# A change to a kernel

A Trainium2 kernel in raw Bass. Each change is traced through the code before it is run; then its result is given, and at the end why.

## The inputs

From the reference program:

~~~python
D_MODEL = 1024
BATCH = 1
SEQ = 512
DEPTH = 2
CONV_WIDTH = 3
A_WIDTH = D_MODEL // 2
A_HEADS = 8
B_WIDTH = D_MODEL // 2
POOL_WINDOWS = (2, 4, 8, 16)
N_POOL_GROUPS = len(POOL_WINDOWS)
POOL_GROUP = B_WIDTH // N_POOL_GROUPS
EVEN_IN = 3 * A_WIDTH + B_WIDTH
HEAD_DIM = 64
N_HEADS = D_MODEL // HEAD_DIM
DILATED_PAIRS = ((128, 1), (512, 4), (2048, 16))
N_REL_BUCKETS = 32
REL_MAX_DISTANCE = 2048
D_FF = 2816
EPS = 1e-6
MASK_VALUE = -1e30
N_EVEN = (DEPTH + 1) // 2
N_ODD = DEPTH // 2
kernel_name = "hybrid_conv_pool_dilated_attn_trunk"
_drawn_inputs = setup_inputs
def setup_inputs(seed: int = 0) -> dict:
    key = jax.random.key(seed)
    ks = jax.random.split(key, 20)
    f32 = jnp.float32
    def nrm(k, shape, scale):
        return jax.random.normal(k, shape, f32) * scale
    return {
        "x": nrm(ks[0], (BATCH, SEQ, D_MODEL), 1.0),
        "rel_bias": nrm(ks[1], (N_REL_BUCKETS, N_HEADS), 0.5),
        "even_norm": 1.0 + nrm(ks[2], (N_EVEN, D_MODEL), 0.02),
        "even_w_in": nrm(ks[3], (N_EVEN, D_MODEL, EVEN_IN), D_MODEL ** -0.5),
        "even_conv_w": nrm(ks[4], (N_EVEN, CONV_WIDTH, A_WIDTH), CONV_WIDTH ** -0.5),
        "even_pool_w": nrm(ks[5], (N_EVEN, N_POOL_GROUPS, POOL_GROUP, POOL_GROUP), POOL_GROUP ** -0.5),
        "even_pool_scale": 1.0 + nrm(ks[6], (N_EVEN, B_WIDTH), 0.02),
        "even_w_out": nrm(ks[7], (N_EVEN, D_MODEL, D_MODEL), D_MODEL ** -0.5),
        "odd_norm": 1.0 + nrm(ks[8], (N_ODD, D_MODEL), 0.02),
        "odd_w_qkv": nrm(ks[9], (N_ODD, D_MODEL, 3 * D_MODEL), D_MODEL ** -0.5),
        "odd_q_norm": 1.0 + nrm(ks[10], (N_ODD, HEAD_DIM), 0.02),
        "odd_k_norm": 1.0 + nrm(ks[11], (N_ODD, HEAD_DIM), 0.02),
        "odd_w_o": nrm(ks[12], (N_ODD, D_MODEL, D_MODEL), D_MODEL ** -0.5),
        "ffn_norm": 1.0 + nrm(ks[13], (DEPTH, D_MODEL), 0.02),
        "ffn_w_up": nrm(ks[14], (DEPTH, D_MODEL, 2 * D_FF), D_MODEL ** -0.5),
        "ffn_conv_w": nrm(ks[15], (DEPTH, CONV_WIDTH, 2 * D_FF), CONV_WIDTH ** -0.5),
        "ffn_conv_b": nrm(ks[16], (DEPTH, 2 * D_FF), 0.02),
        "ffn_w_down": nrm(ks[17], (DEPTH, D_FF, D_MODEL), D_FF ** -0.5),
    }
def setup_inputs(seed=0):
    import zlib
    import numpy as np
    out = dict(_drawn_inputs(seed))
    spreads = {}
    factors = {'even_pool_scale': 5.192,
     'odd_norm': 8.0,
     'odd_q_norm': 8.0,
     'odd_k_norm': 8.0,
     'ffn_norm': 3.309,
     'ffn_conv_b': 3.44}
    for name, (base, spread) in spreads.items():
        noise = np.random.default_rng([zlib.crc32(name.encode()), seed]).standard_normal(out[name].shape)
        drawn = base * np.exp(spread * noise) if base else spread * noise
        out[name] = __import__('jax').numpy.asarray(drawn.astype(out[name].dtype))
    for name, factor in factors.items():
        out[name] = (out[name] * factor).astype(out[name].dtype)
    return out
~~~

## The kernel

This version passes the check below. Parts that the changes do not touch are left out, as marked.

~~~python
from contextlib import ExitStack
import math
import numpy as np
import concourse.bass as bass
from concourse import mybir
F32 = mybir.dt.float32
F32R = mybir.dt.float32r
I32 = mybir.dt.int32
ALU = mybir.AluOpType
ACT = mybir.ActivationFunctionType
P = 128
SEQ = 512
D = 1024
KT = D // P
TB = SEQ // P
D_FF = 2816
FT = D_FF // P
A_WIDTH = D // 2
GROUPS = A_WIDTH // P
POOL_WINDOWS = (2, 4, 8, 16)
PAD = max(POOL_WINDOWS)
TAPS = 3
HEAD = 64
PAIRS = D // (2 * HEAD)
DILATED = ((128, 1), (512, 4), (2048, 16))
BUCKETS = 32
REL_MAX = 2048
EPS = 1e-6
MASKED = -1e30
NVEC = SEQ + 2 * P
RING = 4
SLOT = KT * P
DOWN_SPLIT = (6, 6, 5, 5)
assert sum(DOWN_SPLIT) == FT
FULL = (SLOT,) * RING
DOWN = tuple(n * P for n in DOWN_SPLIT)
QKV = (SLOT, SLOT, SLOT // 2, SLOT // 2)
U_IN = 0
U_OUT = U_IN + 4 * GROUPS
U_UP0 = U_OUT + KT
U_DOWN0 = U_UP0 + 2 * FT
U_QKV = U_DOWN0 + 4 * KT
U_WO = U_QKV + 4 * PAIRS
U_UP1 = U_WO + KT
U_DOWN1 = U_UP1 + 2 * FT
UNITS = U_DOWN1 + 4 * KT
assert all(u % RING == 0 for u in (U_OUT, U_UP0, U_DOWN0, U_QKV, U_WO, U_UP1, U_DOWN1, UNITS))
C_GAIN = 0
C_QK = C_GAIN + 4 * KT
C_CONVA = C_QK + 2
C_PSCALE = C_CONVA + TAPS * GROUPS
C_FFN = C_PSCALE + GROUPS
C_ONE = C_FFN + 2 * FT * 8
C_HEAD = C_ONE + 1
C_INV = C_HEAD + 2
C_IDENT = C_INV + GROUPS * PAD
NPAR = C_IDENT + P
MIX = 0
POOLED = 8
POOLW = 12
QT = 8
KTILE = 12
KREST = ((8, 9), (14, 15))
VT = 10
PT = 16
VW = 4 * HEAD
SCORES = sum(P * (b + 1) for b in range(TB))
PACK = [(3, 0, 512), (2, 512, 384), (0, 896, 128), (1, 1024, 256)]
MAGIC = float(0x5F3759DF)
WARM = 3
def relative_bucket(dist):
    exact = BUCKETS // 2
    if dist < exact:
        return dist
    large = exact + int(math.log(dist / exact) / math.log(REL_MAX / exact) * (BUCKETS - exact))
    return min(large, BUCKETS - 1)
def shape_constants():
    onehot = np.zeros((BUCKETS, NVEC), np.float32)
    count = np.full((2 * PAIRS, NVEC), MASKED, np.float32)
    for y in range(P - 1, P - 1 + SEQ):
        dist = y - (P - 1)
        n = sum(dist % dil == 0 and dist <= window for window, dil in DILATED)
        if n:
            onehot[relative_bucket(dist), y] = 1.0
            count[:, y] = math.log(n)
    return onehot, count
class Steps:
    def __init__(self, eng, sem):
        self.eng, self.sem, self.base, self.n = eng, sem, 0, 0
    def link(self, instruction):
        self.n += 1
        instruction.then_inc(self.sem, 1)
        self.eng.wait_ge(self.sem, self.base + self.n)
    def loop(self, i, first, per):
        self.before = self.base + self.n
        self.base, self.n, self.per = self.before + (i - first) * per, 0, per
    def end(self, rounds):
        assert self.n == self.per, (self.n, self.per)
        self.base, self.n = self.before + rounds * self.per, 0
def trunk(nc, xt, params, onehot, count, rel, poolw, w_in, w_out, w_up, w_down, w_qkv, w_o, out):
    bias_rows = nc.dram_tensor("bias_rows", [2 * PAIRS, NVEC], F32, kind="Internal").ap()
    with ExitStack() as ctx:
        def sb(name, shape, dt=F32):
            return ctx.enter_context(nc.sbuf_tensor(name, shape, dt))
        def sem(name):
            return ctx.enter_context(nc.semaphore(name))
# ... lines 107 to 117 left out
        rstd = sb("rstd", [P, SEQ])
        acc = sb("acc", [P, SEQ])
        sq = sb("sq", [P, SEQ])
        small = sb("small", [P, 5, 16])
        guess = sb("guess", [P, 16], I32)
# ... lines 123 to 125 left out
        def tiles(sizes):
            at, views = 0, []
            for n in sizes:
                views.append(work[:, at:at + n])
                at += n
            assert at <= 6200
            return views
# ... lines 133 to 137 left out
        toep = [t0, t1]
        left_over = sq[:]
        oh_sb, cnt_sb, rel_sb = tiles([NVEC, NVEC, 2 * PAIRS])
        bv_sb = sb("bv_sb", [P, NVEC])
        sq_first = [sq[:], pooled, cs, pin[:, 0:SEQ]]
        nmax = sb("nmax", [P, TB])
        gate = sb("gate", [P, 1])
# ... lines 145 to 147 left out
        bank = [ctx.enter_context(nc.psum_tensor(f"bank{b}", [P, SEQ], F32)) for b in range(4)]
        spt = ctx.enter_context(nc.psum_tensor("spt", [P, 3 * SEQ], F32))
        obank = ctx.enter_context(nc.psum_tensor("obank", [P, SEQ], F32))
# ... lines 151 to 172 left out
        s_sq = sem("s_sq")
        s_acc = sem("s_acc")
        s_ms = sem("s_ms")
        s_rn = sem("s_rn")
        s_bc = sem("s_bc")
# ... lines 178 to 223 left out
        s_of = sem("s_of")
        s_ol = sem("s_ol")
        s_kept = sem("s_kept")
        s_wo0 = sem("s_wo0")
        s_store = sem("s_store")
        def col(c):
            return par[:, bass.ds(c, 1)] if not isinstance(c, int) else par[:, c:c + 1]
        def tile(buf, k):
            if isinstance(k, int):
                return buf[:, k, :]
            return buf[:, bass.ds(k, 1), :].rearrange("p a t -> p (a t)")
        def plain(ap):
            return ap.bitcast(F32)
        ident = par[:, C_IDENT:C_IDENT + P]
        def half(h):
            return slice(h * HEAD, (h + 1) * HEAD)
        def spread(view, dims):
            return bass.AP(tensor=view.tensor, offset=view.offset, ap=[view.ap[0]] + dims)
        bhf = bh[:, :, :].rearrange("p a t -> p (a t)")
        blf = bl[:, :, :].rearrange("p a t -> p (a t)")
        def v_tile(parity):
            at = VT * SEQ + parity * TB * VW
            return blf[:, at:at + TB * VW]
        def v_heads(parity, lo):
            start, step = (HEAD, HEAD) if lo else (0, 3 * HEAD)
            return spread(v_tile(parity)[:, start:start + 1], [[VW, TB], [step, 2], [1, HEAD]])
        assert VT * SEQ + 2 * TB * VW <= PT * SEQ and PT * SEQ + SCORES <= FT * SEQ
        assert QT + 4 <= KTILE and KTILE + 4 <= PT
        assert all(MIX + PAIRS <= k < VT or VT + TB <= k < PT for pair in KREST for k in pair)
        pth = bhf[:, PT * SEQ:PT * SEQ + SCORES]
        ptl = blf[:, PT * SEQ:PT * SEQ + SCORES]
        block = ctx.enter_context(nc.Block())
        @block.sync
        def _(sp):
            def load(u, s, dst, src, first=False):
                if not first:
                    sp.wait_ge(s_lo, u - RING + 1)
                sp.dma_start(dst, src).then_inc(s_raw[s], 16)
            def pick(w, i):
                return w[bass.ds(i, 1)].rearrange("a p n -> (a p) n")
            def x_load(n):
                sp.dma_start(x[:, 2 * n:2 * n + 2, :], xt[:, 2 * n:2 * n + 2, :]).then_inc(s_xin[n], 16)
# ... lines 266 to 275 left out
            load(3, 3, raw[3][:], w_in[3], True)
            for dst, src in ((oh_sb[0:BUCKETS, :], onehot), (cnt_sb[0:2 * PAIRS, :], count),
                             (rel_sb[0:BUCKETS, :], rel)):
                sp.dma_start(dst, src).then_inc(s_setup, 16)
# ... lines 280 to 284 left out
            def residual_loads(base, w):
                with sp.Fori(0, KT // RING) as i:
                    for s in range(RING):
                        load(base + i * 4 + s, s, raw[s][:], pick(w, i * 4 + s))
            def ffn_loads(layer, up, down):
                with sp.Fori(0, FT // 2) as i:
                    for s in range(RING):
                        load(up + i * 4 + s, s, raw[s][:], pick(w_up, i * 4 + (layer * 2 * FT + s)))
                with sp.Fori(0, KT) as i:
                    at = 0
                    for s, n in enumerate(DOWN_SPLIT):
                        load(down + i * 4 + s, s, raw[s][:, 0:n * P],
                             pick(w_down[:, :, at * P:(at + n) * P], i + layer * KT))
                        at += n
            residual_loads(U_OUT, w_out)
            ffn_loads(0, U_UP0, U_DOWN0)
            with sp.Fori(0, PAIRS) as i:
                for s, (at, n) in enumerate(((0, SLOT), (SLOT, SLOT), (2 * SLOT, SLOT // 2),
                                             (2 * SLOT + SLOT // 2, SLOT // 2))):
                    load(U_QKV + i * 4 + s, s, raw[s][:, 0:n], pick(w_qkv[:, :, at:at + n], i))
            residual_loads(U_WO, w_o)
            ffn_loads(1, U_UP1, U_DOWN1)
# ... lines 307 to 311 left out
        def _(pool):
            def rest(u, s, n=SLOT):
                pool.wait_ge(s_hi, u + 1)
                nc.gpsimd.tensor_tensor(wl[s][:, 0:n], raw[s][:, 0:n], plain(wh[s][:, 0:n]),
                                        ALU.subtract).then_inc(s_lo, 1)
            def rests(first, end, sizes):
                with pool.Fori(0, (end - first) // RING) as i:
                    for s in range(RING):
                        rest(i * RING + (first + s), s, sizes[s])
# ... lines 321 to 327 left out
            rests(RING, U_DOWN0, FULL)
            rests(U_DOWN0, U_QKV, DOWN)
            rests(U_QKV, U_WO, QKV)
            rests(U_WO, U_DOWN1, FULL)
            rests(U_DOWN1, UNITS, DOWN)
        @block.scalar
        def _(act):
            def round_unit(q, s, first=False, n=SLOT):
                act.wait_ge(s_raw[s], (q + 1) * 16)
                if not first:
                    act.wait_ge(s_unit, q * RING + (s - RING + 1))
                nc.scalar.activation(wh[s][:, 0:n], raw[s][:, 0:n], ACT.Copy).then_inc(s_hi, 1)
            def ahead(base, i, j, sizes=FULL):
                s = (j + 3) % RING
                round_unit(base // RING + i + (j + 3) // RING, s, n=sizes[s])
            def round_first(k):
                act.wait_ge(s_xin[k // 2], 16)
                nc.scalar.activation(xh[:, k, :], x[:, k, :], ACT.Copy, scale=col(C_GAIN + k)).then_inc(s_xh, 1)
            def square_first(k):
                if k >= len(sq_first):
                    act.wait_ge(s_acc, k - len(sq_first) + 2)
                nc.scalar.activation(sq_first[k % len(sq_first)], x[:, k, :], ACT.Square).then_inc(s_sq, 1)
            def prep(norm, k):
                act.wait_ge(s_x, k + ((norm - 1) * KT + 1))
                act.wait_ge(s_acc, k + (norm * (KT + 1) + 1))
                nc.scalar.activation(tile(xh, k), tile(x, k), ACT.Copy,
                                     scale=col(k + (C_GAIN + norm * KT))).then_inc(s_xh, 1)
                nc.scalar.activation(sq[:], tile(x, k), ACT.Square).then_inc(s_sq, 1)
            def keep_rstd(norm):
                act.wait_ge(s_bc, norm + 1)
                nc.scalar.activation(rstd[:], nbank, ACT.Copy).then_inc(s_rstd, 1)
# ... lines 359 to 380 left out
            for g in range(GROUPS):
                if g == 0:
                    keep_rstd(0)
                else:
                    ahead(U_IN, g, 0)
                ahead(U_IN, g, 1)
                act.wait_ge(s_zc, g + 1)
                nc.scalar.activation(cv, zc[:, 2:], ACT.Copy,
                                     scale=col(C_CONVA + TAPS * g + 2)).then_inc(s_cv, 1)
                ahead(U_IN, g, 2)
                act.wait_ge(s_ya, g + 1)
                nc.scalar.activation(bh[:, MIX + g, :], ya, ACT.Copy).then_inc(s_yah, 1)
                ahead(U_IN, g, 3)
                act.wait_ge(s_pd, g + 1)
                nc.scalar.activation(bh[:, POOLED + g, :], pooled, ACT.Copy).then_inc(s_pdh, 1)
                if g == 0:
                    act.wait_ge(s_bv, 1)
                    act.dma_start(bias_rows, bv_sb[0:2 * PAIRS, :]).then_inc(s_rows, 16)
            for g in range(GROUPS):
                act.wait_ge(s_yb, g + 1)
                nc.scalar.activation(bh[:, MIX + GROUPS + g, :], bank[g][:], ACT.Copy,
                                     scale=col(C_PSCALE + g)).then_inc(s_ybh, 1)
            def residual(norm, base):
                steps = range(KT) if norm == 1 else (None, 2, 3, 4, None, 5, 6, 7)
                for n, m in enumerate(steps):
                    if m is not None:
                        ahead(base, m // RING, m % RING)
                    if n:
                        prep(norm, n - 1)
                prep(norm, KT - 1)
            def ffn(layer, up, down):
                keep = 2 * layer + 1
                def hidden(i, j, first=False):
                    f = i * 2 + (layer * FT + j)
                    c = C_FFN + layer * FT * 8 + j * 8
                    ahead(up, i, 2 * j)
                    if first:
                        keep_rstd(keep)
                    act.wait_ge(s_z, f * 2 + 1)
                    if not first:
                        act.wait_ge(s_silu, f)
                    nc.scalar.activation(ug, zg[j][:, 2:], ACT.Identity, bias=col(i * 16 + (c + 3)),
                                         scale=col(i * 16 + (c + 2))).then_inc(s_id, 1)
                    ahead(up, i, 2 * j + 1)
                    act.wait_ge(s_z, f * 2 + 2)
                    nc.scalar.activation(uu[j], zu[j][:, 2:], ACT.Identity, bias=col(i * 16 + (c + 7)),
                                         scale=col(i * 16 + (c + 6))).then_inc(s_id, 1)
                    if not first:
                        act.wait_ge(s_h, f)
                        nc.scalar.activation(tile(bh, i * 2 + (j - 1)), hf, ACT.Copy).then_inc(s_hh, 1)
                    act.wait_ge(s_t0, f * 2 + 1)
                    nc.scalar.activation(sg, ug, ACT.Silu).then_inc(s_silu, 1)
                hidden(0, 0, True)
                hidden(0, 1)
                with act.Fori(1, FT // 2) as i:
                    hidden(i, 0)
                    hidden(i, 1)
                ahead(down, 0, 0, DOWN)
                act.wait_ge(s_h, (layer + 1) * FT)
                nc.scalar.activation(bh[:, FT - 1, :], hf, ACT.Copy).then_inc(s_hh, 1)
                for s in range(1, RING):
                    ahead(down, 0, s, DOWN)
                with act.Fori(1, KT - 1) as n:
                    ahead(down, n, 0, DOWN)
                    if layer == 0:
                        prep(2, n - 1)
                    for s in range(1, RING):
                        ahead(down, n, s, DOWN)
                ahead(down, KT - 1, 0, DOWN)
                if layer == 0:
                    prep(2, KT - 2)
                    for s in range(1, RING):
                        ahead(down, KT - 1, s, QKV)
                    prep(2, KT - 1)
            residual(1, U_OUT)
            ffn(0, U_UP0, U_DOWN0)
            def stage(p, parity, qkv=True, a=True, b=True):
                if b:
                    round_pt((p - 2) * 2 + 1)
                    if not isinstance(p, int) or p <= PAIRS:
                        round_output(p - 2, 0)
                if a:
                    ahead(U_QKV, p - 1, 3, QKV if qkv else FULL)
                if isinstance(p, int) and p == PAIRS:
                    ahead(U_WO, 0, 0)
                if qkv:
                    if isinstance(p, int) and p == 0:
                        round_unit(U_QKV // RING, 3, n=SLOT // 2)
                        keep_rstd(2)
                    else:
                        ahead(U_QKV, p, 0, QKV)
                    squares(p, 0, parity)
                if b:
                    round_output(p - 2, 1)
                if a:
                    exponentials((p - 1) * 2, 0, p - 1)
                    act.wait_ge(s_vt, p)
                    nc.scalar.activation(v_heads(1 - parity, lo=False),
                                         mbank[:].rearrange("q (b h c) -> q b h c", b=TB, h=2),
                                         ACT.Copy).then_inc(s_vh, 1)
                if qkv:
                    ahead(U_QKV, p, 1)
                    squares(p, 1, parity)
                if a:
                    round_pt((p - 1) * 2)
                if isinstance(p, int) and p == PAIRS:
                    keep_w_o()
                if qkv:
                    ahead(U_QKV, p, 2)
                    act.wait_ge(s_qn, p * 2 + 1)
                    for h in range(2):
                        rows = half(h)
                        nc.scalar.activation(bh[rows, QT + 2 * parity + h, :], qg[rows, :],
                                             ACT.Copy).then_inc(s_qh, 1)
                if a:
                    exponentials((p - 1) * 2 + 1, 1, p - 1)
                if isinstance(p, int) and p == PAIRS:
                    round_output(p - 1, 0)
                    ahead(U_WO, 0, 1)
                if qkv:
                    act.wait_ge(s_qn, p * 2 + 2)
                    for h in range(2):
                        for copy in (h, 1 - h):
                            nc.scalar.activation(bh[half(copy), KTILE + 2 * parity + h, :],
                                                 kg[half(h), :], ACT.Copy).then_inc(s_kh, 1)
            def keep_w_o():
                act.wait_ge(s_lo, U_WO + 1)
                at = slice((KT - 1) * P, KT * P)
                nc.scalar.activation(kept_h[:], plain(wh[0][:, at]), ACT.Copy).then_inc(s_kept, 1)
                nc.scalar.activation(kept_l[:], plain(wl[0][:, at]), ACT.Copy).then_inc(s_kept, 1)
            def round_output(pair, h):
                rows = half(h)
                act.wait_ge(s_pv, pair * 2 + (h + 1))
                nc.scalar.activation(tile(bh, pair + MIX)[rows, :], obank[rows, :],
                                     ACT.Copy).then_inc(s_oh, 1)
            def squares(p, which, parity):
                act.wait_ge(s_unit, p * 4 + (U_QKV + which + 1))
                if not (isinstance(p, int) and p == 0):
                    act.wait_ge(s_st, p)
                nc.scalar.activation((sqq, sqk)[which], bank[which][:], ACT.Square).then_inc(s_qs, 1)
                if not (isinstance(p, int) and p == 0):
                    act.wait_ge(s_ql, p * 4 + (2 * which - 2))
                gain = gqs[:] if which == 0 else col(C_QK + 1)
                nc.scalar.activation((qg, kg)[which], bank[which][:], ACT.Copy,
                                     scale=gain).then_inc(s_qs, 1)
            def exponentials(head, h, pair):
                for n, (b, at, w) in enumerate(PACK):
                    act.wait_ge(s_neg, head * 4 + (n + 1))
                    nc.scalar.activation(sc[:, at:at + w], sc[:, at:at + w], ACT.Exp,
                                         bias=nmax[:, b:b + 1], scale=-1.0,
                                         accum_out=den[:, b:b + 1]).then_inc(s_e, 1)
                if not isinstance(pair, int) or pair < PAIRS - 1:
                    bias_load(h, pair + 1)
            def bias_load(h, pair):
                row = bias_rows[bass.ds(pair * 2 + h, 1), 0:1] if not isinstance(pair, int) else \
                    bias_rows[2 * pair + h:2 * pair + h + 1, 0:1]
                src = bass.AP(tensor=row.tensor, offset=row.offset, ap=[[1, P], [1, SEQ]])
                act.dma_start(toep[h], src).then_inc(s_t[h], 16)
            def round_pt(head):
                act.wait_ge(s_pt, head + 1)
                for at, end in ((0, SEQ), (SEQ, SCORES)):
                    nc.scalar.activation(pth[:, at:end], spt[:, at:end], ACT.Copy).then_inc(s_pth, 1)
            nc.scalar.activation(spare[:], gqs[:], ACT.Exp)
            act.wait_ge(s_rows, 16)
            for h in range(2):
                bias_load(h, 0)
            stage(0, 0, a=False, b=False)
            stage(1, 1, b=False)
            with act.Fori(1, PAIRS // 2) as i:
                stage(i * 2, 0)
                stage(i * 2 + 1, 1)
            stage(PAIRS, 0, qkv=False)
            stage(PAIRS + 1, 1, qkv=False, a=False)
            residual(3, U_WO)
            ffn(1, U_UP1, U_DOWN1)
        @block.vector
        def _(dve):
            steps = Steps(dve, s_small)
            link = steps.link
            def rsqrt(width, finish):
                v, half, t = (small[:, n, 0:width] for n in range(3))
                y = small[:, 4, 0:width]
                g = guess[:, 0:width]
                link(nc.vector.tensor_scalar(g, v.bitcast(I32), -0.5, MAGIC, ALU.mult, ALU.add))
                link(nc.vector.tensor_scalar(half, v, -0.5, None, ALU.mult))
                last = g.bitcast(F32)
                for n in range(3):
                    link(nc.vector.tensor_tensor(t, last, last, ALU.mult))
                    link(nc.vector.tensor_tensor(t, t, half, ALU.mult))
                    if n < 2:
                        link(nc.vector.scalar_tensor_tensor(y, t, 1.5, last, ALU.add, ALU.mult))
                    last = y
                finish(t, y)
            def clear_acc():
                nc.vector.memset(acc[:], 0.0).then_inc(s_acc, 1)
            def prep(norm, k):
                rest_x(norm, k)
                add_squares(norm, k, sq[:])
            def rest_x(norm, k):
                dve.wait_ge(s_xh, k + (norm * KT + 1))
                nc.vector.scalar_tensor_tensor(tile(xl, k), tile(x, k), col(k + (C_GAIN + norm * KT)),
                                               plain(tile(xh, k)), ALU.mult, ALU.subtract).then_inc(s_xl, 1)
            def add_squares(norm, k, squares):
                dve.wait_ge(s_sq, k + (norm * KT + 1))
                dve.wait_ge(s_acc, k + (norm * (KT + 1) + 1))
                nc.vector.tensor_tensor(acc[:], acc[:], squares, ALU.add).then_inc(s_acc, 1)
            def norm_rsqrt(norm):
                dve.wait_ge(s_ms, norm + 1)
                link(nc.vector.tensor_scalar(small[:, 0, 0:TB], nbank[:, 0:TB], EPS, None, ALU.add))
                if norm == 2:
                    link(nc.vector.tensor_scalar(epsv[:], small[:, 0, 0:TB], EPS, None, ALU.mult))
                rsqrt(TB, lambda t, y: nc.vector.scalar_tensor_tensor(
                    small[:, 3, 0:TB], t, 1.5, y, ALU.add, ALU.mult).then_inc(s_rn, 1))
            def rest_half(u):
                first = slice(0, SLOT // 2)
                nc.vector.tensor_tensor(wl[u][:, first], raw[u][:, first], plain(wh[u][:, first]),
                                        ALU.subtract).then_inc(s_lo_a, 1)
            link(nc.vector.memset(gate[:], 0.0))
            clear_acc()
            dve.wait_ge(s_par, 16)
            link(nc.vector.tensor_scalar(gqs[:], col(C_QK), HEAD ** -0.5, None, ALU.mult))
            rest_x(0, 0)
            dve.wait_ge(s_hi_a, 1)
            rest_half(0)
            for k in range(1, 4):
                rest_x(0, k)
            dve.wait_ge(s_hi, 2)
            rest_half(1)
            for k in range(4, KT):
                rest_x(0, k)
            dve.wait_ge(s_warm, 1)
            for k in range(KT):
                add_squares(0, k, sq_first[k % len(sq_first)])
            norm_rsqrt(0)
            dve.wait_ge(s_setup, 48)
            dve.wait_ge(s_bvmm, 2)
            heads = 2 * PAIRS
            link(nc.vector.tensor_tensor(bv_sb[0:heads, 0:SEQ], obank[0:heads, :],
                                         cnt_sb[0:heads, 0:SEQ], ALU.add))
            nc.vector.tensor_tensor(bv_sb[0:heads, SEQ:NVEC], rbank[0][0:heads, 0:NVEC - SEQ],
                                    cnt_sb[0:heads, SEQ:NVEC], ALU.add).then_inc(s_bv, 1)
            link(nc.vector.memset(zc[:, 0:2], 0.0))
            for buf in (pin, pa, pb):
                link(nc.vector.memset(buf[:, 0:PAD], 0.0))
            dve.wait_ge(s_pwh, 1)
            nc.vector.tensor_tensor(bl[:, POOLW, :], poolraw, plain(bh[:, POOLW, :]),
                                    ALU.subtract).then_inc(s_pwl, 1)
            dve.wait_ge(s_rstd, 1)
            for g in range(GROUPS):
                def scaled(dst, j):
                    dve.wait_ge(s_unit, U_IN + 4 * g + j + 1)
                    return nc.vector.tensor_tensor(dst, bank[j][:], rstd[:], ALU.mult)
                scaled(hs, 0).then_inc(s_inev, 1)
                scaled(cs, 1).then_inc(s_inev, 1)
                dve.wait_ge(s_inev, 4 * g + 2)
                nc.vector.tensor_tensor(zc[:, 2:], hs, cs, ALU.mult).then_inc(s_zc, 1)
                dve.wait_ge(s_cv, g + 1)
                for tap in (1, 0):
                    link(nc.vector.scalar_tensor_tensor(cv, zc[:, tap:tap + SEQ], col(C_CONVA + TAPS * g + tap),
                                                        cv, ALU.mult, ALU.add))
                scaled(cs, 2).then_inc(s_inev, 1)
                dve.wait_ge(s_inev, 4 * g + 3)
                nc.vector.tensor_tensor(ya, cs, cv, ALU.mult).then_inc(s_ya, 1)
                dve.wait_ge(s_yah, g + 1)
                nc.vector.tensor_tensor(bl[:, MIX + g, :], ya, plain(bh[:, MIX + g, :]),
                                        ALU.subtract).then_inc(s_yal, 1)
                scaled(pin[:, PAD:], 3).then_inc(s_inev, 1)
                dve.wait_ge(s_inev, 4 * g + 4)
                src, n = pin, 1
                for step in range(g + 1):
                    dst = (pa, pb)[step % 2]
                    link(nc.vector.tensor_tensor(dst[:, PAD:], src[:, PAD:], src[:, PAD - n:PAD - n + SEQ], ALU.add))
                    src, n = dst, 2 * n
                assert n == POOL_WINDOWS[g]
                link(nc.vector.scalar_tensor_tensor(pooled, src[:, PAD:], 1.0 / n, pin[:, PAD:],
                                                    ALU.mult, ALU.subtract))
                inv = par[:, C_INV + g * PAD:C_INV + (g + 1) * PAD]
                link(nc.vector.tensor_tensor(small[:, 0, :], src[:, PAD:2 * PAD], inv, ALU.mult))
                nc.vector.tensor_tensor(pooled[:, 0:PAD], small[:, 0, :], pin[:, PAD:2 * PAD],
                                        ALU.subtract).then_inc(s_pd, 1)
                dve.wait_ge(s_pdh, g + 1)
                nc.vector.tensor_tensor(bl[:, POOLED + g, :], pooled, plain(bh[:, POOLED + g, :]),
                                        ALU.subtract).then_inc(s_pdl, 1)
            for g in range(GROUPS):
                dve.wait_ge(s_ybh, g + 1)
                nc.vector.scalar_tensor_tensor(bl[:, MIX + GROUPS + g, :], bank[g][:], col(C_PSCALE + g),
                                               plain(bh[:, MIX + GROUPS + g, :]),
                                               ALU.mult, ALU.subtract).then_inc(s_ybl, 1)
            def add_residual(n, used, block_bank, done=s_unit):
                dve.wait_ge(done, used)
                nc.vector.tensor_tensor(tile(x, n), block_bank, tile(x, n), ALU.add).then_inc(s_x, 1)
            def start_norm(norm):
                dve.wait_ge(s_ms, norm)
                clear_acc()
            def residual(phase, base):
                start_norm(phase + 1)
                for n in range(KT):
                    early = phase == 2 and n < RING
                    if early and n == 0:
                        add_residual(n, 1, bank[n][:], s_wo0)
                    else:
                        add_residual(n, base + n + 1, bank[n][:] if early else rbank[n % 2])
                    if n:
                        prep(phase + 1, n - 1)
                prep(phase + 1, KT - 1)
                norm_rsqrt(phase + 1)
            def ffn(layer, up, down):
                for buf in zg + zu:
                    link(nc.vector.memset(buf[:, 0:2], 0.0))
                dve.wait_ge(s_rstd, 2 * layer + 2)
                def hidden(i, j, first=False):
                    f = i * 2 + (layer * FT + j)
                    c = C_FFN + layer * FT * 8 + j * 8
                    for n, buf in enumerate((zg[j], zu[j])):
                        dve.wait_ge(s_unit, i * 4 + (up + 2 * j + n + 1))
                        nc.vector.tensor_tensor(buf[:, 2:], bank[2 * j + n][:], rstd[:],
                                                ALU.mult).then_inc(s_z, 1)
                    if not first:
                        finish(f, 1 - j)
                    for tap, done, before in ((1, s_t1, s_id), (0, s_t0, s_t1)):
                        for n, (z, u) in enumerate(((zg[j], ug), (zu[j], uu[j]))):
                            dve.wait_ge(before, f * 2 + (n + 1))
                            nc.vector.scalar_tensor_tensor(
                                u, z[:, tap:tap + SEQ], col(i * 16 + (c + 4 * n + tap)), u,
                                ALU.mult, ALU.add).then_inc(done, 1)
                    if not first:
                        rest(f, i * 2 + (j - 1))
                def finish(f, j):
                    dve.wait_ge(s_silu, f)
                    dve.wait_ge(s_t0, f * 2)
                    if not isinstance(f, int) or f > 1:
                        dve.wait_ge(s_hl, f - 1)
                    nc.vector.tensor_tensor(hf, sg, uu[j], ALU.mult).then_inc(s_h, 1)
                def rest(f, k):
                    dve.wait_ge(s_hh, f)
                    nc.vector.tensor_tensor(tile(bl, k), hf, plain(tile(bh, k)), ALU.subtract).then_inc(s_hl, 1)
                hidden(0, 0, True)
                hidden(0, 1)
                with dve.Fori(1, FT // 2) as i:
                    hidden(i, 0)
                    hidden(i, 1)
                finish((layer + 1) * FT, 1)
                rest((layer + 1) * FT, FT - 1)
                if layer == 0:
                    start_norm(2)
                    add_residual(0, down + 4, rbank[0])
                    add_residual(1, down + 8, rbank[1])
                    prep(2, 0)
                    with dve.Fori(1, KT // 2) as i:
                        for j in range(2):
                            add_residual(i * 2 + j, i * 8 + (down + 4 * j + 4), rbank[j])
                            prep(2, i * 2 + (j - 1))
                    prep(2, KT - 1)
                    norm_rsqrt(2)
                else:
                    with dve.Fori(0, KT // 2) as i:
                        for j in range(2):
                            add_residual(i * 2 + j, i * 8 + (down + 4 * j + 4), rbank[j])
            residual(0, U_OUT)
            ffn(0, U_UP0, U_DOWN0)
            def scores(head, h, p):
                dve.wait_ge(s_t[h], p * 16)
                dve.wait_ge(s_s, head + 1)
                nc.vector.memset(gate[:], 0.0)
                for b, at, w in PACK:
                    u = w - 1
                    nc.vector.tensor_tensor_reduce(
                        sc[:, at:at + w], spt[:, at:at + w], toep[h][:, u::-1], -1.0, 3e38, ALU.add, ALU.min,
                        nmax[:, b:b + 1]).then_inc(s_neg, 1)
            def probabilities(head):
                dve.wait_ge(s_e, head * 4 + 4)
                link(nc.vector.reciprocal(rden[:], den[:]))
                for b, at, w in PACK:
                    nc.vector.tensor_scalar(sc[:, at:at + w], sc[:, at:at + w], rden[:, b:b + 1],
                                            None, ALU.mult).then_inc(s_p, 1)
            def rest_pt(head):
                for n, (at, end) in enumerate(((0, SEQ), (SEQ, SCORES))):
                    dve.wait_ge(s_pth, head * 2 + (n + 1))
                    nc.vector.tensor_tensor(ptl[:, at:end], spt[:, at:end], plain(pth[:, at:end]),
                                            ALU.subtract).then_inc(s_ptl, 1)
            def stage(p, parity, qkv=True, a=True, b=True):
                if b:
                    rest_pt((p - 2) * 2 + 1)
                    if not isinstance(p, int) or p <= PAIRS:
                        rest_output(p - 2, 0)
                if a:
# ... lines 767 to 776 left out
                if qkv:
                    dve.wait_ge(s_st, p + 1)
                    ms = small[:, 0, :].rearrange("q (w b h) -> q w b h", w=2, b=TB)
                    link(nc.vector.tensor_tensor(
                        ms, mbank[:, 0:16].rearrange("q (w b h) -> q w b h", w=2, b=TB),
                        spread(epsv[:], [[0, 2], [1, TB], [0, 2]]), ALU.add))
                    rsqrt(16, lambda t, y: widen(0))
                    widen(1)
# ... lines 785 to 794 left out
                if a:
                    probabilities((p - 1) * 2 + 1)
                if isinstance(p, int) and p == PAIRS:
                    rest_output(p - 1, 0)
                if qkv:
                    dve.wait_ge(s_unit, p * 4 + (U_QKV + 4))
                    if a:
                        dve.wait_ge(s_vt, p)
# ... lines 803 to 808 left out
            def rest_output(pair, h):
                rows = half(h)
                dve.wait_ge(s_oh, pair * 2 + (h + 1))
                if h or not isinstance(pair, int) or pair:
                    dve.wait_ge(s_ol, pair * 2 + h)
                nc.vector.tensor_tensor(left_over[rows, :], obank[rows, :],
                                        plain(tile(bh, pair + MIX)[rows, :]), ALU.subtract).then_inc(s_of, 1)
                dve.wait_ge(s_of, pair * 2 + (h + 1))
                nc.vector.tensor_tensor(tile(bl, pair + MIX)[rows, :], obank[half(1 - h), :],
                                        left_over[rows, :], ALU.add).then_inc(s_ol, 1)
            def widen(which):
                c = which * 2 * TB
                t, y = (spread(small[:, n, c:c + 1], [[1, 2 * TB], [0, HEAD]]) for n in (2, 4))
                wide = (rq, rk)[which].rearrange("q (c e) -> q c e", e=HEAD)
                nc.vector.scalar_tensor_tensor(wide, t, 1.5, y, ALU.add, ALU.mult).then_inc(s_r, 1)
            def normalise(p, which, parity):
                dve.wait_ge(s_rb, p * 2 + (which + 1))
                dve.wait_ge(s_qs, p * 4 + (2 * which + 2))
                buf = (qg, kg)[which]
                nc.vector.tensor_tensor(buf, mbank[:], buf, ALU.mult).then_inc(s_qn, 1)
# ... lines 829 to 833 left out
            stage(1, 1, b=False)
            with dve.Fori(1, PAIRS // 2) as i:
                steps.loop(i, 1, 2 * (1 + 10 + 2))
                stage(i * 2, 0)
                stage(i * 2 + 1, 1)
            steps.end(PAIRS // 2 - 1)
            stage(PAIRS, 0, qkv=False)
            stage(PAIRS + 1, 1, qkv=False, a=False)
            residual(2, U_WO)
            ffn(1, U_UP1, U_DOWN1)
        @block.tensor
        def _(pe):
            mm = nc.tensor.matmul
            def product(dst, s, at, hi, lo, first, last):
                w = slice(at * P, (at + 1) * P)
                mm(dst, wh[s][:, w], hi, start=first, stop=False)
                mm(dst, wh[s][:, w], lo, start=False, stop=False)
                return mm(dst, wl[s][:, w], hi, start=False, stop=last)
            def unit_ready(u):
                pe.wait_ge(s_lo, u + 1)
            def project(dst, u, s, buf_h=xh, buf_l=xl, at=0):
                unit_ready(u)
                for k in range(KT):
                    last = product(dst, s, k, buf_h[:, at + k, :], buf_l[:, at + k, :], k == 0, k == KT - 1)
                last.then_inc(s_unit, 1)
            def norm_stats(norm):
                pe.wait_ge(s_acc, (norm + 1) * (KT + 1))
                for b in range(TB):
                    last = mm(nbank[:, b:b + 1], acc[:, b * P:(b + 1) * P], col(C_ONE), start=True, stop=True)
                last.then_inc(s_ms, 1)
            def norm_spread(norm):
                pe.wait_ge(s_rn, norm + 1)
                for b in range(TB):
                    r = spread(small[:, 3, b:b + 1], [[0, P]])
                    last = nc.tensor.transpose(nbank[:, b * P:(b + 1) * P], r, ident)
                last.then_inc(s_bc, 1)
            def first_two(norm, u):
                for k in range(KT):
# ... lines 872 to 876 left out
                    for n in range(2):
# ... lines 878 to 880 left out
                        if k == KT - 1:
                            last.then_inc(s_unit, 1)
            pe.wait_ge(s_acc, 1)
            for n in range(WARM):
                last = mm(obank[:], acc[:, 0:P], acc[:], start=True, stop=True)
            last.then_inc(s_warm, 1)
            def in_part(j, k0, k1):
                for k in range(k0, k1):
                    last = product(bank[j][:], j, k, xh[:, k, :], xl[:, k, :], k == 0, k == KT - 1)
                if k1 == KT:
                    last.then_inc(s_unit, 1)
# ... lines 892 to 908 left out
            pe.wait_ge(s_setup, 48)
            heads = 2 * PAIRS
            mm(obank[0:heads, :], rel_sb[0:BUCKETS, :], oh_sb[0:BUCKETS, 0:SEQ], start=True, stop=True).then_inc(s_bvmm, 1)
            mm(rbank[0][0:heads, 0:NVEC - SEQ], rel_sb[0:BUCKETS, :], oh_sb[0:BUCKETS, SEQ:NVEC],
               start=True, stop=True).then_inc(s_bvmm, 1)
# ... lines 914 to 924 left out
            def out_tile(k):
                for n in range(2):
                    last = product(rbank[n], n, k, bh[:, MIX + k, :], bl[:, MIX + k, :], k == 0, k == KT - 1)
                    if k == KT - 1:
                        last.then_inc(s_unit, 1)
# ... lines 930 to 941 left out
            for g in range(GROUPS):
                pe.wait_ge(s_ybl, g + 1)
                out_tile(GROUPS + g)
            def residual(phase, base, first=0):
                for n in range(first, KT):
                    if n >= RING + 2 or first == 2:
                        pe.wait_ge(s_x, phase * KT + n - 1)
                    project(rbank[n % 2], base + n, n % RING, bh, bl, MIX)
            residual(0, U_OUT, first=2)
            def ffn(layer, up, down):
                norm = 2 * layer + 1
                first_two(norm, up)
                for j in (2, 3):
                    project(bank[j][:], up + j, j)
                with pe.Fori(1, FT // 2) as i:
                    for j in range(4):
                        pe.wait_ge(s_z, i * 4 + (layer * 2 * FT + j - 3))
                        project(bank[j][:], i * 4 + (up + j), j)
                def down_block(i, j, first=False):
                    k = 0
                    for s, count_ in enumerate(DOWN_SPLIT):
                        unit_ready(i * 8 + (down + 4 * j + s))
                        if first:
                            pe.wait_ge(s_hl, layer * FT + k + count_)
                        for at in range(count_):
                            last = product(rbank[j], s, at, bh[:, k, :], bl[:, k, :], k == 0, k == FT - 1)
                            k += 1
                        last.then_inc(s_unit, 1)
                down_block(0, 0, True)
                down_block(0, 1)
                with pe.Fori(1, KT // 2) as i:
                    for j in range(2):
                        pe.wait_ge(s_x, i * 2 + (norm * KT + j - 1))
                        down_block(i, j)
            ffn(0, U_UP0, U_DOWN0)
            def qkv_part(p, which, s, k0, k1, at=0):
                for k in range(k0, k1):
                    last = product(bank[which][:], s, k - at, xh[:, k, :], xl[:, k, :], k == 0, k == KT - 1)
                return last
            def free_bank(p, which):
                if not (isinstance(p, int) and p == 0):
                    if which == 2:
                        pe.wait_ge(s_vf, p)
                    else:
                        pe.wait_ge(s_qs, p * 4 + (2 * which - 2))
            def score_blocks(head, h, parity, first=False):
                pe.wait_ge(s_ql, (head - h) * 2 + 4)
                pe.wait_ge(s_kh, (head - h) * 2 + 4)
                both, rest_k = bh[:, QT + 2 * parity + h, :], bl[:, KREST[parity][h], :]
                for n, (b, at, w) in enumerate(PACK):
                    if n < 2 and not first:
                        pe.wait_ge(s_ptl, head * 2 + (n - 1))
                    q = slice(b * P, (b + 1) * P)
                    mm(spt[:, at:at + w], both[:, q], bh[:, KTILE + 2 * parity + h, 0:w], start=True, stop=False)
                    last = mm(spt[:, at:at + w], both[:, q], rest_k[:, 0:w], start=False, stop=True)
                last.then_inc(s_s, 1)
            def transposes(head):
                where = {b: at for b, at, _ in PACK}
                for n, (b, _, _) in enumerate(PACK):
                    pe.wait_ge(s_p, head * 4 + (n + 1))
                    for j in range(b + 1):
                        dst = where[TB - 1 - j]
                        last = nc.tensor.transpose(spt[:, dst + (b - j) * P:dst + (b - j + 1) * P],
                                                   sc[:, where[b] + j * P:where[b] + (j + 1) * P], ident)
                last.then_inc(s_pt, 1)
            def outputs(pair, h, parity):
                if h == 0:
                    pe.wait_ge(s_vl, pair + 1)
                if h or not isinstance(pair, int) or pair:
                    pe.wait_ge(s_ol, pair * 2 + h)
                where = {b: (at, w) for b, at, w in PACK}
                for j in range(TB):
# ... lines 1014 to 1017 left out
                    for n, pt in enumerate((pth, ptl)):
                        last = mm(obank[:, j * P:SEQ], v_tile(parity)[:, at_v:at_v + P], pt[:, at:at + w],
                                  start=j == 0 and n == 0, stop=j == TB - 1 and n == 1)
                last.then_inc(s_pv, 1)
            def stage(p, parity, qkv=True, a=True, b=True):
                begin = isinstance(p, int) and p == 0
                if begin:
                    first_two(2, U_QKV)
                elif qkv:
                    free_bank(p, 0)
                    unit_ready(p * 4 + U_QKV)
                    if b:
                        qkv_part(p, 0, 0, 0, 6)
                    else:
                        qkv_part(p, 0, 0, 0, 3)
                        spread_norm(0, 0)
# ... lines 1034 to 1037 left out
                if qkv and not begin:
                    qkv_part(p, 0, 0, 6, KT).then_inc(s_unit, 1)
                    free_bank(p, 1)
                    unit_ready(p * 4 + (U_QKV + 1))
                    qkv_part(p, 1, 1, 0, 3 if b else 5)
                if a:
                    score_blocks((p - 1) * 2, 0, 1 - parity, first=not b)
# ... lines 1045 to 1048 left out
                if qkv and not begin:
                    qkv_part(p, 1, 1, 3 if b else 5, KT).then_inc(s_unit, 1)
                if qkv:
                    free_bank(p, 2)
                    unit_ready(p * 4 + (U_QKV + 2))
                    qkv_part(p, 2, 2, 0, 2)
                if a:
# ... lines 1056 to 1070 left out
                if qkv:
                    unit_ready(p * 4 + (U_QKV + 3))
                    qkv_part(p, 2, 3, 4, 5, at=KT // 2)
                    if not begin:
# ... lines 1075 to 1079 left out
            def turn_v(pair):
                pe.wait_ge(s_vf, pair + 1)
                pe.wait_ge(s_qn, pair * 2 + 2)
                for n in range(TB):
                    last = nc.tensor.transpose(mbank[:, n * P:(n + 1) * P], vf[:, n * P:(n + 1) * P], ident)
                last.then_inc(s_vt, 1)
            def spread_norm(p, which):
                pe.wait_ge(s_r, p * 2 + (which + 1))
                if which:
                    pe.wait_ge(s_qn, p * 2 + 1)
                for n in range(TB):
                    last = nc.tensor.transpose(mbank[:, n * P:(n + 1) * P],
                                               (rq, rk)[which][:, n * P:(n + 1) * P], ident)
                last.then_inc(s_rb, 1)
            stage(0, 0, a=False, b=False)
            stage(1, 1, b=False)
            with pe.Fori(1, PAIRS // 2) as i:
                stage(i * 2, 0)
                stage(i * 2 + 1, 1)
            def wo_part(n, k0, k1):
                if k0 == 0:
                    unit_ready(U_WO + n)
                for k in range(k0, k1):
                    pe.wait_ge(s_ol, 2 * k + 2)
                    last = product(bank[n][:], n, k, bh[:, MIX + k, :], bl[:, MIX + k, :], k == 0, k == KT - 1)
                if k1 == (KT if n else KT - 1):
                    last.then_inc(s_unit, 1)
            end = PAIRS - 1
            pe.wait_ge(s_qs, 4 * PAIRS)
            wo_part(0, 0, 5)
            transposes(2 * end - 1)
# ... lines 1111 to 1130 left out
            for k in range(5):
                product(rbank[0], 0, k, bh[:, MIX + k, :], bl[:, MIX + k, :], k == 0, False)
            pe.wait_ge(s_ol, 2 * KT)
            hi, lo = bh[:, MIX + KT - 1, :], bl[:, MIX + KT - 1, :]
            mm(bank[0][:], kept_h[:], hi, start=False, stop=False)
# ... lines 1136 to 1144 left out
def column_tiles(w):
    k, n = w.shape
    return w.reshape(k // P, P, n // P, P).transpose(2, 1, 0, 3).reshape(n // P, P, k)
def pack_params(even_norm, odd_norm, ffn_norm, q_norm, k_norm, conv_a, pool_scale, ffn_w, ffn_b):
# ... lines 1149 to 1154 left out
    out[:, C_PSCALE:C_FFN] = pool_scale[0].reshape(GROUPS, P).T
    taps = np.concatenate([ffn_w, ffn_b[:, None]], axis=1)
    taps = taps.reshape(2, TAPS + 1, 2, FT, P).transpose(4, 0, 3, 2, 1)
    out[:, C_FFN:C_ONE] = taps.reshape(P, -1)
# ... lines 1159 to 1165 left out
def build(nc, shapes):
    ins = [nc.dram_tensor(name, shape, F32, kind="ExternalInput").ap() for name, shape in shapes.items()]
    out = nc.dram_tensor("out_t", [KT, P, SEQ], F32, kind="ExternalOutput").ap()
    trunk(nc, *ins, out)
def kernel(x, rel_bias, even_norm, even_w_in, even_conv_w, even_pool_w, even_pool_scale, even_w_out,
# ... lines 1171 to 1177 left out
    up = np.stack([column_tiles(w) for w in a(ffn_w_up)])
    qkv = column_tiles(a(odd_w_qkv)[0]).reshape(3, PAIRS, P, D)
    arrays = {
        "xt": a(x)[0].T.reshape(KT, P, SEQ).transpose(1, 0, 2),
# ... lines 1182 to 1190 left out
        "w_down": np.concatenate([column_tiles(w) for w in a(ffn_w_down)]),
        "w_qkv": qkv.transpose(1, 2, 0, 3).reshape(PAIRS, P, 3 * D),
        "w_o": column_tiles(a(odd_w_o)[0]),
    }
# ... lines 1195 to 1198 left out
    got = result.results[0]["out_t"]
    return np.ascontiguousarray(got.reshape(D, SEQ).T)[None]
~~~

## The check

Each version is built for the chip and then run in the instruction-level simulator with its race detector on. The run must end, and the outputs must be finite and agree with the reference within bounds. A version can fail by a data race, a semaphore race, a deadlock, NaN or inf, wrong values, a read of memory that it has not written, or a refusal by the build. The simulator fills memory that was never written with NaN and refuses most reads of bytes that still belong to an earlier tile.

## Change 1, to the kernel above

~~~diff
--- before.py
+++ after.py
@@ -481,12 +481,12 @@
                 if qkv:
                     ahead(U_QKV, p, 1)
                     squares(p, 1, parity)
+                    ahead(U_QKV, p, 2)
                 if a:
                     round_pt((p - 1) * 2)
                 if isinstance(p, int) and p == PAIRS:
                     keep_w_o()
                 if qkv:
-                    ahead(U_QKV, p, 2)
                     act.wait_ge(s_qn, p * 2 + 1)
                     for h in range(2):
                         rows = half(h)
@@ -573,17 +573,19 @@
                 finish(t, y)
             def clear_acc():
                 nc.vector.memset(acc[:], 0.0).then_inc(s_acc, 1)
-            def prep(norm, k):
+            def prep(norm, k, total=None):
                 rest_x(norm, k)
-                add_squares(norm, k, sq[:])
+                add_squares(norm, k, sq[:], total)
             def rest_x(norm, k):
                 dve.wait_ge(s_xh, k + (norm * KT + 1))
                 nc.vector.scalar_tensor_tensor(tile(xl, k), tile(x, k), col(k + (C_GAIN + norm * KT)),
                                                plain(tile(xh, k)), ALU.mult, ALU.subtract).then_inc(s_xl, 1)
-            def add_squares(norm, k, squares):
+            def add_squares(norm, k, squares, total=None):
+                before = acc[:] if total is None else total
+                after = acc[:] if total is None or k == KT - 1 else total
                 dve.wait_ge(s_sq, k + (norm * KT + 1))
                 dve.wait_ge(s_acc, k + (norm * (KT + 1) + 1))
-                nc.vector.tensor_tensor(acc[:], acc[:], squares, ALU.add).then_inc(s_acc, 1)
+                nc.vector.tensor_tensor(after, before, squares, ALU.add).then_inc(s_acc, 1)
             def norm_rsqrt(norm):
                 dve.wait_ge(s_ms, norm + 1)
                 link(nc.vector.tensor_scalar(small[:, 0, 0:TB], nbank[:, 0:TB], EPS, None, ALU.add))
@@ -673,7 +675,12 @@
                 dve.wait_ge(s_ms, norm)
                 clear_acc()
             def residual(phase, base):
-                start_norm(phase + 1)
+                total = obank[:] if phase == 2 else None
+                if phase == 2:
+                    dve.wait_ge(s_ms, phase + 1)
+                    nc.vector.memset(total, 0.0).then_inc(s_acc, 1)
+                else:
+                    start_norm(phase + 1)
                 for n in range(KT):
                     early = phase == 2 and n < RING
                     if early and n == 0:
@@ -681,8 +688,8 @@
                     else:
                         add_residual(n, base + n + 1, bank[n][:] if early else rbank[n % 2])
                     if n:
-                        prep(phase + 1, n - 1)
-                prep(phase + 1, KT - 1)
+                        prep(phase + 1, n - 1, total)
+                prep(phase + 1, KT - 1, total)
                 norm_rsqrt(phase + 1)
             def ffn(layer, up, down):
                 for buf in zg + zu:
~~~

### Trace

1. The hunks in diff order.
- ACT `stage`: `ahead(U_QKV, p, 2)` moves from after `round_pt`/`keep_w_o` to just after `squares(p, 1, parity)`. It touches `wh[1]`, `raw[1]`, `s_raw[1]`, `s_unit` and `s_hi`.
- DVE `prep` and `add_squares`: a new argument `total` selects the source and destination of the sum. It touches `acc`, `total`, `s_acc` and `s_sq`.
- DVE `residual`, start: for phase 2, `total = obank[:]`, a wait on `s_ms`, and a memset of `obank` that increments `s_acc`.
- DVE `residual`, loop: `total` is passed to `prep` eight times.

2. Hunk 1, values. `ahead(base, i, j)` has `s = (j + 3) % RING`, so j = 2 gives slot 1 and q = U_QKV/4 + p + 1. Its waits are `s_raw[1] >= (q+1)*16` and `s_unit >= q*4 + 1 - 3` = U_QKV + 4p + 2. Can the earlier position wait for something that needs `round_pt`? `squares(p, 1)` directly above begins with `act.wait_ge(s_unit, p * 4 + (U_QKV + which + 1))`, which is U_QKV + 4p + 2, the same number. The `s_unit` wait therefore adds nothing.

3. Hunk 1, raw data. The load of unit u = U_QKV + 4p + 5 waits for `s_lo >= u - 3` = U_QKV + 4p + 2. PE issued unit U_QKV + 4p + 1 behind `pe.wait_ge(s_lo, u + 1)`, also U_QKV + 4p + 2. The load queued before it, of unit U_QKV + 4p + 4, needs only one less. At p = 1, p = 4 and p = 7 the offsets are 6, 18 and 30, on both sides. At p = 7 the unit is U_WO + 1, loaded by `residual_loads(U_WO, w_o)` with full size. Slot 1 is SLOT wide in both `QKV` and `FULL`. No transpose, score or `s_pth` event lies on this path, so no cycle forms.

4. Hunk 1, order and overwriting. Pool takes `s_hi` by count, so does the order of increments change? `ahead(p, 1)` still precedes `ahead(p, 2)`, and `ahead(p, 3)` still comes at the next stage. Only `round_pt`, which increments `s_pth`, and `keep_w_o` are crossed. `keep_w_o` runs at p = PAIRS with `qkv=False`, where no moved call exists. The write to `wh[1]` follows PE's last use of slot 1 through `s_unit`, and Pool's read of the old `wh[1]` through `s_lo`, on which PE's unit depended. For p = 0, `first_two` is partly left out, but `squares(0, 1)` waits for the same count before the moved call.

5. Hunk 2, callers without `total`. With `total is None`, `before` and `after` are both `acc[:]`, also inside the `Fori` of `prep(2, i * 2 + (j - 1))`. The test `k == KT - 1` is skipped there by the `or`, so an index expression is never compared. The initial `add_squares(0, k, sq_first[...])` keeps its old form.

6. Hunk 3, counts. `start_norm(3)` was `dve.wait_ge(s_ms, 3)` plus a memset with one increment. The new branch waits for `phase + 1` = 3 and increments once. Norms 0 to 2 leave `s_acc` at 27, and the memset makes 28. ACT's `prep(3, 0)` waits for 0 + 27 + 1 = 28 and DVE's add 0 for 28. Add 3 waits for 31, add 7 for 35, and it leaves 36. `norm_stats(3)` waits for 4 * 9 = 36. All counts agree.

7. Chain through `obank`. Each add reads what the preceding DVE instruction on that bank wrote. The Trainium skill (VectorE, the DRAIN section) warns that a same-engine read after write needs a semaphore. Here `dve.wait_ge(s_acc, k + (norm * (KT + 1) + 1))` is reached only after the previous memset or add has incremented, so the chain is covered. Adds 0 to 6 write `obank`. Add 7 reads `obank` and writes all of `acc[:]`, which is what `norm_stats` reads. `acc` need not be cleared, since it is only a destination. Its last reader was `norm_stats(2)`, closed by `s_ms >= 3`.

8. Operand legality. `tensor_tensor(after, before, squares)` has one PSUM input, `obank`, and one SBUF input, `sq`. The PSUM page of the Trainium skill allows VectorE one PSUM tensor input and 4-byte writes. `obank` is F32, [128, 512], exactly one bank, so both the memset and the add fit. The arithmetic remains fp32 from a zero start, so the values match the old sum. No matmul accumulates onto this data on the printed lines, so `has_written` does not matter.

9. Who held `obank` before the memset? PE's `outputs(7, 1)` increments `s_pv`; ACT's `round_output(7, 1)` waits for it, reads, and brings `s_oh` to 16. DVE's `rest_output(7, 1)` has `dve.wait_ge(s_oh, pair * 2 + (h + 1))` = 16. Its call is inside left-out lines of `stage`. Could it come after the memset? PE needs `pe.wait_ge(s_ol, 2 * KT)` = 16 for the last out-projection tiles, and the printed tail of DVE after `stage(PAIRS + 1, ...)` contains no such call. It must lie in `stage`, ahead of `residual(2, U_WO)`. The memset thus follows every PE and ACT access of the last head, and DVE's own reads precede it on its FIFO queue.

10. Who touches `obank` after the memset? The printed PE work targets `bank[n]`, `rbank[0]`, `rbank[1]` and `nbank`. The definitions of `rbank`, `nbank` and `mbank` are left out. Eight banks are taken by `bank` (4), `spt` (3) and `obank` (1), so these names are views. `rbank[0]` is not `obank`, because the two relative-bias matmuls fill both before DVE reads both. If `nbank` were `obank`, `norm_stats(3)` would still write only after `s_acc` 36, when add 7 has finished. If `rbank[1]` were `obank`, block n = 5 would collide with the sum. The printed lines do not show that, and the three banks of `spt` have room for two `rbank` views and `nbank`. ACT's printed work in this phase reads `x` and `nbank`, not `obank`.

11. Neighbours. `sq` doubles as `left_over`. ACT's first square of norm 3 waits for `s_acc` 28, which the memset raises after `rest_output(7, 1)` on the same FIFO queue, as the `acc` memset did. `add_residual` uses `bank` and `rbank` with `s_wo0`, `s_unit` and `s_x`, all unchanged. The final FFN never calls `prep`, so no later code expects a cleared `acc`.

12. Weighing. The moved rounding repeats a wait already met. The new sum keeps every count and is legal. The riskiest new access is the memset of `obank` after attention, closed by the `s_oh` wait of 16 in `rest_output`. The remaining doubt is the unseen binding of `rbank[1]` and the left-out PE lines near the end, where a collision would be a data race. On the printed lines the forecast is a pass.

Verdict before the run: it passes the check (chance of passing: 83 in 100).

### Result

The version failed with a data race.

~~~text
RaceCondition: Single-core race (core 0)
WRITE(obank) without proper synchronization with prior op READ(obank) which is DVE instruction #821, but this WRITE is only synchronized with DVE instructions through #820.
Prior Instruction I-2885 : DVE TensorTensor wait:S[s_of]>=16 out=[dt.float32r@bl_set+724480:[[11264, 64], [1, 512]]] in=[dt.float32@obank_set:[[512, 64], [1, 512]], dt.float32@sq_set+32768:[[512, 64], [1, 512]]] op=AluOpType.add  update:S[s_ol]++1
Current Instruction I-2887 : DVE Memset wait:S[s_ms]>=3 out=[dt.float32@obank_set:[[512, 128], [1, 512]]] mode=Const constant=0  update:S[s_acc]++1
  F
~~~

## Trying a fix

The prior instruction, I-2885, is DVE #821, the last add of `rest_output(7, 1)`: it waits for `s_of` 16, reads the other half's 64 rows of `obank`, reads `sq` as `left_over`, and raises `s_ol`. The current one, I-2887, is the added memset of all 128 rows, waiting only for `s_ms` 3. That count closed long before, at norm 2, and the preceding `s_of` wait covers DVE only through #820. Step 9 let FIFO order stand for completion. The old `acc` memset did not touch `obank`. A repair must make DVE wait for #821. Each of 8 pairs raises `s_ol` twice, so 2 * PAIRS = 16 covers it. The wait belongs directly before the memset; inside `rest_output` it would burden every head. The adds already wait on `s_acc`, and `sq` is freed behind this memset.

~~~diff
--- before.py
+++ after.py
@@ -679,4 +679,5 @@
                 if phase == 2:
                     dve.wait_ge(s_ms, phase + 1)
+                    dve.wait_ge(s_ol, 2 * PAIRS)
                     nc.vector.memset(total, 0.0).then_inc(s_acc, 1)
                 else:
~~~

The new wait holds the memset until the last `obank` read has completed. Its 16 increments all come from earlier DVE instructions, and PE already waits for the same count, so no deadlock forms and no count changes. Later adds are chained by `s_acc`, 28 to 36. The remaining risk is a hidden second race, if `rbank[1]` or a left-out PE write shares `obank`; three banks of `spt` make that unlikely. Chance of passing: 88 in 100.

The patched version passed the check.

The run confirms that one completion wait clears the reported race and that no further fault shows; the patched version was not run on a chip. It cures the fault and keeps both parts of the change. The memset can no longer overlap the end of the last `rest_output`. The moved `ahead` call was not tested alone. The forecast's "three banks of `spt` make that unlikely" guesses at left-out view definitions.

## Why change 1 failed

The rule, from the message, is that DVE issue order does not order a write after an earlier DVE read of the same bytes; a wait that can only end after the read has completed, or an explicit drain, is needed. In the passing kernel the memset hit `acc`, whose last reader is covered by the `s_ms` wait, and PE's `outputs` rewrote `obank` only after waiting on `s_ol`.

The Trainium skill (VectorE, the DRAIN section) gives measured stale reads where a read follows a write on the same engine with no semaphore between them. The race here is a write after a read, and neither version was run on a chip, so harm there is not shown.

The trace in hindsight. Step 9 went wrong. It examined exactly this pair and closed it with "DVE's own reads precede it on its FIFO queue". Step 7 had just applied the need for a semaphore to the sum's own chain but not to this neighbour. Step 12 then named the `s_oh` wait of 16 as the closing line; that wait only permits the first read of `obank` to start and proves nothing about the end of either.

The printed code offers a comparison: `add_squares` waits on `s_acc` before each access, and `finish` waits on `s_hl` before overwriting `hf`. Nothing of that kind stood between the last `rest_output` and the memset.

Step 6 compared the counts correctly, but never asked which event the `s_ms` wait orders, now that the buffer was different. The bank doubt in step 10 was no fault in the run: the patched version passed with the same banks.

To carry over. When an accumulator moves to another buffer, find that buffer's last reader, including one on the same Vector engine, and check that the first overwrite waits for that reader's completion, through its own increment, through a later one that can only come after it, or, on the same engine, through an explicit drain. The wait inherited from the old buffer was chosen for the old buffer's readers and need not cover the new one's.
